# Two-layer sequence mixer with gated linear recurrences, delta-rule state and retention

A Trainium2 kernel in Tile, and a series of changes to it. Each change is traced through the code, then its result is given.

The kernel keeps the feature-major activations as a high and a low F32R tile, `hh` and `hl`, and `mm3` forms each product from three TensorE matmuls into PSUM. A list of items pulls weight chunks in the order of `self.wq`, runs the dense matmuls and evacuates each PSUM tile. Recurrent work such as `rw_prep`, `rw_all` and `norm` runs as generator streams, whose steps are emitted between the matmuls under the clock estimates of `account`. SBUF tiles come from shared rings such as "g2" (22 slots), "g4" (19) and "unit" (8), and PSUM tiles from rings of 4. Tile derives all semaphores from the tile accesses, so reads, overwrites and slot reuse are ordered by the emitted program.

## The inputs

The reference program's inputs, by name, type and shape:

~~~text
x: float32 [1, 512, 1024]
c: float32 [1, 1024]
w_ada: float32 [2, 1024, 3072]
b_ada: float32 [2, 3072]
w_in: float32 [2, 1024, 6272]
hg_lower_bounds: float32 [2, 512]
hg_norm_g: float32 [2, 512]
rw_mu: float32 [2, 2176]
rw_w0: float32 [2, 512]
rw_w_up: float32 [2, 64, 512]
rw_a0: float32 [2, 512]
rw_a_up: float32 [2, 64, 512]
rw_k_k: float32 [2, 512]
rw_k_a: float32 [2, 512]
rw_r_k: float32 [2, 8, 64]
rw_v0: float32 [1, 512]
rw_v_down: float32 [1, 1024, 32]
rw_v_up: float32 [1, 32, 512]
rw_gn_g: float32 [2, 512]
rw_gn_b: float32 [2, 512]
w_branch_hg: float32 [2, 512, 1024]
w_branch_rw: float32 [2, 512, 1024]
w_out: float32 [2, 1024, 1024]
ln_g: float32 [2, 1024]
ln_b: float32 [2, 1024]
norm_pre_2: float32 [2, 1024]
norm_post_2: float32 [2, 1024]
lru_w_in_2: float32 [1, 1024, 3072]
lru_conv_w_2: float32 [1, 4, 1536]
lru_conv_b_2: float32 [1, 1536]
lru_w_a_2: float32 [1, 16, 96, 96]
lru_b_a_2: float32 [1, 1536]
lru_w_x_2: float32 [1, 16, 96, 96]
lru_b_x_2: float32 [1, 1536]
lru_lambda_2: float32 [1, 1536]
lru_w_out_2: float32 [1, 1536, 1024]
ret_w_in_2: float32 [1, 1024, 6144]
ret_w_out_2: float32 [1, 2048, 1024]
~~~

## The kernel

This version passes the check below. Parts that the changes do not touch are left out, as marked.

~~~python
from contextlib import ExitStack
import math
import numpy as np
import concourse.bass as bass
import concourse.tile as tile
from concourse import mybir
F32 = mybir.dt.float32
F32R = mybir.dt.float32r
I32 = mybir.dt.int32
AF = mybir.ActivationFunctionType
ALU = mybir.AluOpType
PSUM = bass.MemoryType.PSUM
DRAM = bass.MemoryType.DRAM
P = 128
T = 512
NINV = 5
AD0 = (0, 2, 1000.0)
WAP = True
NHG = 1
RNY = 1
NY = 2
IVJ = (-1, -1)
ADM, ADJ, ADQ = AD0
FS = 3
LC = 1
LD = 7
MO = 0
RQ = 1e9
LOW = -300.0
BRW = (0, 6, -1e9)
NB = 4
ML, MLB = (6, 4, 3), (6, 4, 3)
LKB = (4, 2, 4)
HIQ, HIS = 0.0, 3000.0
MG = (0.0, 0.0, 0.0, 0.0)
QINV = 1500.0
SL = 6000.0
PL = (1, 0, 0, 0)
D = 1024
KD = D // P
NTT = T // P
C = 64
NC = T // C
ALPHA = 4.0 ** 0.25
EXPM = math.exp(-0.5)
COLS = {}
def _cols_plan():
    n = 0
    def add(name, k):
        nonlocal n
        COLS[name] = n
        n += k
# ... lines 53 to 63 left out
NCOLS = _cols_plan()
G_Q, G_F, G_ZH, G_R, G_K, G_V, G_ZR, G_WA, G_GH, G_GR = 0, 4, 12, 16, 20, 24, 28, 32, 33, 41
SET0 = [G_F, G_Q, G_F + 1, G_Q + 1]
SET1 = [G_F + 2, G_Q + 2, G_F + 3, G_Q + 3]
def _fm(w, groups):
    k = w.shape[0] // P
    v = w.reshape(k, P, w.shape[1] // P, P)
    return [np.ascontiguousarray(v[:, :, g, :].transpose(1, 0, 2)).reshape(P, k * P) for g in groups]
def _fm4(w, groups):
    v = w.reshape(KD // 2, 2, P, w.shape[1] // P, P)[:, :, :, groups, :]
    return [np.ascontiguousarray(v[c].transpose(1, 0, 2, 3)).reshape(P, D) for c in range(KD // 2)]
def _tm(w, c0):
    k = w.shape[0] // P
    v = w[:, c0:c0 + 512].reshape(k // 2, 2, P, 512)
    return [np.ascontiguousarray(v[c].transpose(1, 0, 2)).reshape(P, D) for c in range(k // 2)]
WPLAN = {}
def _weights(a):
    out = []
    def put(key, arrs):
        WPLAN[key] = len(out)
        out.extend(arrs)
# ... lines 85 to 126 left out
LPAIRS = [(0, 0), (1, 0), (0, 1), (1, 1), (2, 1), (1, 2), (2, 2)]
_PARTS = [(0, 128, 0, 128), (0, 64, 96, 128), (96, 128, 0, 64), (0, 128, 0, 128), (0, 32, 64, 128), (64, 128, 0, 32),
          (0, 128, 0, 128)]
GBLOCKS = [(k, m, slice(r0, r1), slice(f0, f1)) for (k, m), (r0, r1, f0, f1) in zip(LPAIRS, _PARTS)]
GFULL, GPARTS = (0, 3, 6), (1, 2, 4, 5)
# ... lines 132 to 158 left out
CONSTS, CPLAN = _consts()
NCONST = CPLAN["cos"][0]
# ... lines 161 to 171 left out
    def put(key, vec):
        vec = vec.reshape(-1, P)
        cols[:, COLS[key]:COLS[key] + vec.shape[0]] = vec.T
# ... lines 175 to 202 left out
TABLES = {AF.Sigmoid: ("sigmoid",), AF.Exp: ("exp",), AF.Tanh: ("exp", "sigmoid"), AF.Sqrt: ("sqrt",), AF.Silu: ("silu",)}
def tokens(x, t):
    return x[t] if isinstance(x, list) else x[:, P * t:P * t + P]
class Engine:
    def __init__(self, k, eng, name):
        self.k, self.eng, self.name = k, eng, name
    def __getattr__(self, m):
        f = getattr(self.eng, m)
        def call(*a, **kw):
            r = f(*a, **kw)
            self.k.account(self.name, m, a, kw)
            return r
        return call
class Engines:
    def __init__(self, k, nc):
        self.vector, self.scalar = Engine(k, nc.vector, "DVE"), Engine(k, nc.scalar, "ACT")
        self.gpsimd, self.tensor, self.sync = Engine(k, nc.gpsimd, "POOL"), Engine(k, nc.tensor, "PE"), Engine(k, nc.sync, "SP")
class Stream:
    def __init__(self, gen, queue, margin):
        self.gen, self.queue, self.margin, self.ready, self.alive = gen, queue, margin, 0.0, True
class Kernel:
    NG2, NG4 = 22, 19
    def __init__(self, ctx, tc, ap, dbg=None):
# ... lines 226 to 233 left out
        pool = lambda name, **kw: ctx.enter_context(tc.tile_pool(name=name, **kw))
        self.con = pool("con", bufs=1)
        self.hp = pool("hp", bufs=1)
        self.sb = pool("sb", bufs=1)
        self.ps = pool("ps", bufs=4, space=PSUM)
        self.dr = pool("dr", bufs=1, space=DRAM)
        self.n = 0
        self.items, self.wq = [], []
        self.n_dma = self.n_split = self.n_got = self.n_done = 0
        self.raws, self.ready, self.pend = [], [], []
        self.look(3, 2, 2)
        self.side, self.draining, self.shared = [], False, ()
        self.xd = [self.dr.tile([P, D], F32, tag=f"xd{t}", name=f"xd{t}") for t in range(4)]
        self.mgd = [self.dr.tile([P, T], F32, tag=f"mgd{j}", name=f"mgd{j}") for j in range(8)]
        self.vfirst = [self.dr.tile([P, T], F32, tag=f"vf{j}", name=f"vf{j}") for j in range(4)]
        hh = self.hp.tile([P, KD, T], F32R, tag="hh", name="hh")
        hl = self.hp.tile([P, KD, T], F32R, tag="hl", name="hl")
        self.hh, self.hl = hh, hl
        self.h = [(hh[:, k, :], hl[:, k, :]) for k in range(KD)]
        self.hnames = (hh.tensor.name, hl.tensor.name)
    def account(self, eng, m, a, kw):
        self.n_emitted += 1
        aps = [x for x in list(a) + list(kw.values()) if isinstance(x, bass.AP)]
        if not aps:
            return
        out = kw.get("out", aps[0])
        size = [math.prod(x.shape[1:]) for x in aps]
        n = max(size)
        src = [x for x in aps if x is not out]
        if m.startswith("dma_start"):
            t = max(size) * 4 * out.shape[0] / 360.0
            t0 = max([self.clk["SP"], self.clk["PE"]] + [self.avail.get(x.tensor.name, 0.0) for x in src])
            self.clk["SP"] = max(self.clk["SP"], self.clk["PE"]) + max(450.0, t)
            self.avail[out.tensor.name] = t0 + 3500.0 + t
            return
        wait, own = 135.0, None
        if out.tensor.name in self.shared:
            cost = 1.05 * n + 197 if eng == "DVE" else 2.13 * n + 250
            src = []
        elif eng == "PE":
            wait = 200.0
            m_n = max(size[0], size[1])
            if m == "transpose":
                cost = 0.85 * m_n
            elif aps[-1].dtype == F32:
                cost = 1.67 * m_n * (0.75 if size[1] == 64 else 0.5 if size[1] == 32 else 1.0) + 2.5
            else:
                cost = 0.417 * m_n + 2.5
        elif eng == "DVE":
            one = m in ("tensor_scalar", "tensor_copy") and not any(x.tensor.name in self.before for x in src)
            cost = {"reciprocal": 6.25, "memset": 0.52}.get(m, 0.52 if one else 1.04) * n + 68
            if n > 1 and any(z == 1 for z in size[1:]):
                cost += 60
            own = 127.0
        elif eng == "ACT":
            cost = 0.833 * n + (52 if any(x.tensor.name in self.before for x in src) else 93) + 90 * (len(src) > 1)
            fn = next((x for x in a if isinstance(x, AF)), None)
            table = TABLES.get(fn)
            if table and self.table not in table:
                cost += 1283
                self.table = table[0]
            own = 210.0
        else:
            cost = 0.83 * n + 60 if m == "memset" else 2.12 * n + 147
            own = 102.0
        t0 = max([self.clk[eng]] + [self.avail.get(y, 0.0) + (own or 0.0) - wait if own and self.by.get(y) == eng else
                                    self.avail.get(y, 0.0) for x in src for y in self.parts(x)])
        if eng == "PE":
            t0 = max(t0, self.used.get(self.before.get(out.tensor.name), 0.0))
        self.clk[eng] = t0 + cost
        end = t0 + cost + wait
        for x in src:
            self.used[x.tensor.name] = end
        for y in self.parts(out):
            self.by[y] = eng
            self.avail[y] = end
        if "accum_out" in kw:
            self.avail[kw["accum_out"].tensor.name] = end
        self.last = max(self.last, end)
    def parts(self, x):
        nm = x.tensor.name
        if nm not in self.hnames:
            return [nm]
        o = x.offset % T
        return [(nm, t) for t in range(o // P, (o + x.shape[-1] - 1) // P + 1)]
    def nm(self, s):
        self.n += 1
        return f"{s}{self.n}"
    def g2(self, s, shape=(P, T), dt=F32):
        return self.sb.tile(list(shape), dt, tag="g2", name=self.nm(s), bufs=self.NG2)
    def g4(self, s, shape=(P, D), dt=F32):
        return self.sb.tile(list(shape), dt, tag="g4", name=self.nm(s), bufs=self.NG4)
    def unit(self, s, shape, dt=F32):
        return self.sb.tile(list(shape), dt, tag="unit", name=self.nm(s), bufs=8)
    def small(self, s, shape, bufs=4):
        return self.sb.tile(list(shape), F32, tag="sm_" + s, name=self.nm(s), bufs=bufs)
    def pg(self, s="pg", shape=(P, T), tag="g"):
        t = self.ps.tile(list(shape), F32, tag=tag, name=self.nm(s))
        ring = self.rings.setdefault(tag, [])
        ring.append(t.tensor.name)
        self.before[t.tensor.name] = ring[-5] if len(ring) > 4 else None
        return t
    def pt(self, s="pt", shape=(P, T)):
        return self.pg(s, shape, "s")
    def col(self, name, l, j=0, n=1):
        o = COLS[(name, l)] + j
        return self.cols[:, o:o + n]
    def cst(self, name):
        o, n = CPLAN[name]
        return self.consts[:, o:o + n]
    def item(self, chunks, fn):
        self.items.append(fn)
        self.wq.extend(chunks)
    def spawn(self, gen, queue=3000.0, margin=0.0):
        st = Stream(gen, queue, margin)
        self.side.append(st)
        return st
# ... lines 351 to 365 left out
    def drain(self, *sts):
        self.draining = True
        for st in sts:
            while st.alive:
                n = self.n_emitted
                self.step(st)
                if self.n_emitted == n and st.alive:
                    for other in list(self.side):
                        if other is st:
                            break
                        self.step(other)
        self.draining = False
# ... lines 378 to 404 left out
    def load(self):
        while self.n_dma < len(self.wq) and self.n_dma - self.n_split < self.raws_ahead:
# ... lines 407 to 410 left out
            self.n_dma += 1
    def look(self, live, ahead, raws, slack=6000.0):
        self.pool_slack = slack
        self.live = self.maxlive = live
        self.raws_ahead = raws
        self.ahead = ahead
    def chunk(self, key, i=0):
        assert self.wq[self.n_got] == (key, i), (self.wq[self.n_got], key, i)
        if not self.ready:
            self.prefetch()
        self.n_got += 1
        w = self.ready.pop(0)
        self.lows(len(self.ready))
        self.prefetch()
        return w
    def done(self, n=1):
        self.n_done += n
    def mm3(self, out, l, r, start, stop):
        mm = self.nc.tensor.matmul
        mm(out, l[0], r[0], start=start, stop=False)
        mm(out, l[0], r[1], start=False, stop=False)
        mm(out, l[1], r[0], start=False, stop=stop)
    def split(self, src, nm, unit=False, pool=False, out=None):
        if out is not None:
            self.nc.scalar.copy(out[0], src)
            (self.nc.gpsimd if pool else self.nc.vector).tensor_sub(out[1], src, out[0].bitcast(F32))
            return out
        t = (self.unit if unit else self.g4)(nm, (P, 2, T), F32R)
        self.nc.scalar.copy(t[:, 0, :], src)
        (self.nc.gpsimd if pool else self.nc.vector).tensor_sub(t[:, 1, :], src, t[:, 0, :].bitcast(F32))
        return t[:, 0, :], t[:, 1, :]
    def fm_cols(self, w, o, acts, ps=None):
        ps = ps if ps is not None else self.pg()
        n = len(acts)
        for k in range(n):
            sl = slice(o + P * k, o + P * k + P)
            self.mm3(ps, (w[0][:, sl], w[1][:, sl]), acts[k], k == 0, k == n - 1)
            if k < n - 1:
                self.tick()
        return ps
    def fm(self, key, i, evac, tag="g"):
        def run():
            w = self.chunk(key, i)
            ps = self.fm_cols(w, 0, self.h, self.pg(tag=tag))
            self.done()
            evac(ps)
            self.tick()
        self.item([(key, i)], run)
    def tm_part(self, key, c, c0, acts, pss, n, evac=None):
        w = self.chunk(key, c)
        for t in range(4):
            for q in range(2):
                k = 2 * c + q
                sl = slice(512 * q, 512 * q + 512)
                self.mm3(pss[t], [tokens(x, t) for x in acts[k]],
                         (w[0][:, sl], w[1][:, sl]), k == 0, k == n - 1)
                if q == 0:
                    self.tick()
            if evac is not None and 2 * c + 2 == n:
                evac(t, pss[t])
            if t == 3:
                self.done()
            self.tick()
    def tm(self, key, acts, evac, nk=KD):
        def run():
            a = acts()
            pss = [self.pg() for _ in range(4)]
            for c in range(nk // 2):
                self.tm_part(key, c, 0, a, pss, nk, evac)
        self.item([(key, c) for c in range(nk // 2)], run)
    def newton(self, x, y, q, pool=False):
        V, G = self.nc.vector, self.nc.gpsimd
        V.tensor_scalar(y.bitcast(I32), x.bitcast(I32), 1, None, ALU.logical_shift_right)
        V.tensor_scalar(y.bitcast(I32), y.bitcast(I32), -1, 0x5F3759DF, ALU.mult, ALU.add)
        if pool:
            G.tensor_scalar(x, x, -0.5, None, ALU.mult)
        for _ in range(3):
            if pool:
                G.tensor_tensor(q, y, y, op=ALU.mult)
                G.tensor_tensor(q, q, x, op=ALU.mult)
                G.tensor_scalar(q, q, 1.5, None, ALU.add)
                G.tensor_tensor(y, y, q, op=ALU.mult)
            else:
                V.tensor_mul(q, y, x)
                V.scalar_tensor_tensor(q, q, -0.5, y, ALU.mult, ALU.mult)
                V.scalar_tensor_tensor(y, q, 1.5, y, ALU.add, ALU.mult)
            yield
    def rsqrt(self, x, y, q, pool=False):
        for _ in self.newton(x, y, q, pool):
            pass
    def recip(self, out, in_):
        self.nc.vector.reciprocal(out, in_)
    def prologue(self):
        nc = self.nc
        self.cols = self.con.tile([P, NCOLS], F32, tag="cols", name="cols")
        nc.scalar.dma_start(out=self.cols, in_=self.ap["cols"])
        self.sc_load()
        self.eps = self.con.tile([P, 4], F32, tag="eps", name="eps")
        for i, e in enumerate((1e-5, 1e-6, 64e-5)):
            nc.gpsimd.memset(self.eps[:, i:i + 1], e)
        self.consts = self.con.tile([P, NCONST], F32, tag="consts", name="consts")
        self.ident = self.cst("ident")
        self.mlev = self.con.tile([P, 160], I32, tag="mlev", name="mlev")
        self.cond = [self.con.tile([P, 24], F32, tag=f"cond{l}", name=f"cond{l}") for l in range(2)]
        self.omu = [self.con.tile([P, 17], F32, tag=f"omu{l}", name=f"omu{l}") for l in range(2)]
        self.oka = [self.con.tile([P, 4], F32, tag=f"oka{l}", name=f"oka{l}") for l in range(2)]
    def sc_load(self):
        self.sc_row = self.g4("sc_row")
        self.nc.sync.dma_start(out=self.sc_row, in_=self.ap["c"].to_broadcast([P, D]))
        self.nc.scalar.activation(self.sc_row, self.sc_row, AF.Silu)
# ... lines 521 to 527 left out
    def constants(self, ml):
        nc = self.nc
        nc.vector.tensor_copy(self.mlev, ml[:, 0:160])
    def bounds(self):
        nc = self.nc
        V = nc.vector
        b0, b1 = self.col("lb", 0, 0, 4), self.col("lb", 1, 0, 4)
        t = self.con.tile([P, 40], F32, tag="lbt", name="lbt")
# ... lines 536 to 557 left out
    def lru_rate(self):
        nc = self.nc
        n8 = self.n8 = self.con.tile([P, 2, 12], F32, tag="n8", name="n8")
        t = self.small("gm", [P, 4, 12], bufs=2)
        lam = self.col("lam", 0, 0, 12)
        ab, ex, z, z2 = (t[:, i, :] for i in range(4))
        V = nc.vector
        V.tensor_scalar(ab, lam, -1.0, None, ALU.mult)
        V.tensor_max(ab, ab, lam)
        nc.scalar.activation(ex, ab, AF.Exp, scale=-1.0)
        V.tensor_scalar(z, ex, 2.0, None, ALU.add)
        self.recip(z, z)
        V.tensor_mul(z, z, ex)
        V.tensor_mul(z2, z, z)
        V.memset(ab, 1.0 / 23.0)
        yield
        for i in range(10, -1, -1):
            V.tensor_mul(ab, ab, z2)
            V.tensor_scalar(ab, ab, 1.0 / (2 * i + 1), None, ALU.add)
            if i % 3 == 0:
                yield
        V.tensor_mul(ab, ab, z)
        V.tensor_scalar(z, lam, -1.0, 0.0, ALU.mult, ALU.max)
        V.scalar_tensor_tensor(n8[:, 1, :], ab, 2.0, z, ALU.mult, ALU.add)
        V.tensor_scalar(n8[:, 1, :], n8[:, 1, :], 8.0, None, ALU.mult)
        V.tensor_scalar(n8[:, 0, :], n8[:, 1, :], -1.0, None, ALU.mult)
    def ada_load(self, l, i):
        raw = self.g4("ada")
        self.nc.sync.dma_start(out=raw, in_=self.ap["ada"][l, i])
        return raw
    def ada_tile(self, l, i, raw=None):
        nc = self.nc
        raw = raw or self.ada_load(l, i)
        acc = self.cond[l][:, i:i + 1]
        nc.vector.scalar_tensor_tensor(raw, raw, 1.0, self.sc_row, ALU.mult, ALU.mult, accum_out=acc)
        if i >= 8:
            nc.vector.tensor_scalar(acc, acc, self.col("b_ada", l, i), 1.0, ALU.add, ALU.add)
        else:
            nc.vector.tensor_add(acc, acc, self.col("b_ada", l, i))
    def ada_stream(self, tiles):
        self.sc_load()
        yield
        raw = self.ada_load(*tiles[0])
        yield
        for q, (l, i) in enumerate(tiles):
            this = raw
            if q + 1 < len(tiles):
                raw = self.ada_load(*tiles[q + 1])
            self.ada_tile(l, i, this)
            if ADM is not None:
                self.last = max(self.last, self.avail[raw.tensor.name] + ADM)
            yield
        self.sc_row = None
    def gate_row(self, l):
        nc = self.nc
        row = [self.g2("grow") for _ in range(2)]
        for hf in range(2):
            ps = self.pt()
            for q in range(4):
                i = 16 + 4 * hf + q
                nc.tensor.matmul(ps[:, P * q:P * q + P], self.cond[l][:, i:i + 1].to_broadcast([P, P]), self.ident,
                                 start=True, stop=True)
            nc.scalar.copy(row[hf], ps)
        return row
    def row(self, i):
        r = [self.g2("row") for _ in range(2)]
        for hf in range(2):
            self.nc.scalar.dma_start(out=r[hf], in_=self.ap["rows"][i:i + 1, 512 * hf:512 * hf + 512].to_broadcast([P, T]))
        return r
    def first_set(self, evacs):
# ... lines 628 to 672 left out
    def next_set(self, key, evacs):
        def run():
# ... lines 675 to 677 left out
            for hf in range(2):
# ... lines 679 to 681 left out
                for i, (m, k) in enumerate(order):
# ... lines 683 to 688 left out
                    if i % 2 == 1:
                        self.tick()
                    if hf == 1 and k == KD - 1:
                        evacs[m](pss[m])
            self.maxlive = self.live
            self.done(4)
        self.item([(key, c) for c in range(4)], run)
    def shift(self, ps, l, i, nmx):
        nc = self.nc
        t = self.g2(nmx)
        nc.scalar.activation(t, ps, AF.Identity, scale=self.omu[l][:, i:i + 1])
        nc.vector.scalar_tensor_tensor(t[:, 1:T], ps[:, 0:T - 1], self.col("mu", l, i), t[:, 1:T], ALU.mult, ALU.add)
        return t
    def rw_lowrank(self, l, ps):
        nc = self.nc
        wa = self.shift(ps, l, 16, "wa")
        nc.scalar.activation(wa[0:64], wa[0:64], AF.Tanh)
        up = self.g2("up")
        nc.scalar.dma_start(out=up, in_=self.ap["ups"][l])
        self.wa, self.up = wa, up
    def rw_prep(self, l, j, st, Q):
        nc = self.nc
        V, S, G, PE = nc.vector, nc.scalar, nc.gpsimd, nc.tensor
        ks, rs, vs = st.pop("k"), st.pop("r"), st.pop("v")
        while j >= 2 and self.preps[j - 2].alive or self.n_hg <= min(j + NHG, 3):
            yield
        if j == 0:
            self.wa, self.up = (self.split(x, n, True, WAP) for x, n in ((self.wa, "wa"), (self.up, "up")))
            Q["dc"] = self.small("dc", [P, 4, NC], bufs=1)
            Q["SV"] = [self.g4("SV", (P, 2, 4, 2, C)) for _ in range(4)]
            Q["A"] = self.sb.tile([P, 4, NC, C], F32, tag="A", name=self.nm("A"), bufs=1)
            for q in range(2):
                G.memset(Q["SV"][0][64 * q:64 * q + 64, q, :, 0, :], 0.0)
            Q["U"], Q["BT"], Q["bv"] = {}, {}, {}
        sl = slice(P * j, P * j + P)
        c3 = lambda t: t.rearrange("p (c t) -> p c t", t=C)
        if l == 0:
            nc.sync.dma_start(out=self.vfirst[j], in_=vs)
        else:
# ... lines 728 to 730 left out
            PE.matmul(p, self.vu[0:32, sl], self.vd[0:32, :], start=True, stop=True)
            S.activation(vm, p, AF.Sigmoid, bias=self.col("v0", 1, j))
            V.tensor_sub(vf, vf, vs)
            V.tensor_mul(vf, vf, vm)
# ... lines 735 to 746 left out
        G.memset(wi, 0.0)
        S.copy(wi[:, ::C], W[:, ::C])
        G.memset(W[:, ::C], 0.0)
        yield
        V.tensor_tensor_scan(W, W, wi, 0.0, ALU.mult, ALU.add)
        p = self.pt("ss", (P, 4, 2))
        for t in range(4):
            PE.matmul(p[:, t, :], sq[:, P * t:P * t + P], self.cst("bones")[:, ::64], start=True, stop=True)
        ss = self.small("ss2", [P, 3, 8], bufs=1)
        V.tensor_scalar(ss[:, 0, :], p.rearrange("p a b -> p (a b)"), 1e-24, None, ALU.max)
        self.rsqrt(ss[:, 0, :], ss[:, 1, :], ss[:, 2, :], PL[0])
        S.copy(Q["dc"][:, j, :], W[:, C - 1::C])
        yield
        for b in range(0, T, 256):
            self.recip(wi[:, b:b + 256], W[:, b:b + 256])
            if b:
                S.copy(sq.rearrange("p (a b) -> p a b", b=64), ss[:, 1, :, None].to_broadcast([P, 8, 64]))
            yield b < RNY
        p = self.pt("rn")
        for t in range(4):
            PE.transpose(p[:, P * t:P * t + P], sq[:, P * t:P * t + P], self.ident)
        kk = self.g2("kk")
        V.scalar_tensor_tensor(kk, ks, self.col("k_k", l, j), p, ALU.mult, ALU.mult)
        S.activation(sq, a, AF.Identity, scale=self.col("k_a", l, j), bias=self.oka[l][:, j:j + 1])
        V.tensor_mul(ks, ks, sq)
        yield
        U = Q["U"][j] = [self.unit("U", (P, 4, 5, C)) for _ in range(2)]
        own = [slice(64 * q, 64 * q + 64) for q in range(2)]
        oth = own[::-1]
        bk = self.g4("bk", (P, NC, 2, C))
        for hc in range(2):
            u, cs = U[hc], slice(4 * hc, 4 * hc + 4)
            for q in range(2):
                o = own[q]
                V.tensor_mul(u[o, :, 2 * q, 1:C], c3(kk)[o, cs, 1:C], c3(W)[o, cs, 0:C - 1])
                S.copy(u[o, :, 2 * q, 0:1], c3(kk)[o, cs, 0:1])
            V.tensor_mul(u[:, :, 1, :], c3(rs)[:, cs, :], c3(W)[:, cs, :])
            yield
        V.tensor_mul(kk, kk, a)
# ... lines 786 to 790 left out
        A = Q["A"][:, j]
        BT = Q["BT"][j] = [self.g2("BT", (P, 2, 4, C)) for _ in range(2)]
# ... lines 793 to 825 left out
    def rw_all(self, l, Q):
        nc = self.nc
        V, S, G, PE = nc.vector, nc.scalar, nc.gpsimd, nc.tensor
# ... lines 829 to 832 left out
        A = Q["A"]
        Av = A.rearrange("p e c t -> p (e c) t")
        B, X = self.g4("Bb", (P, 32, 32)), self.g4("Xb", (P, 32, 32))
# ... lines 836 to 841 left out
        B = bt(B)
# ... lines 843 to 884 left out
        yT = [self.g4("yT", (P, 2, T)) for _ in range(2)]
        yT = [yT[e // 2][:, e % 2, :] for e in range(4)]
        gns = []
        def norm(hf, c0, c1):
            n = c1 - c0
            yh = y[hf][:, c0:c1]
            yy = yh.rearrange("p c e v -> p (c e) v")
            m = self.small("gm", [P, 3, 16], bufs=2)[:, :, 0:4 * n]
            sq = self.g4("sq", (P, 16, C))[:, 0:4 * n]
            yield
            V.tensor_reduce(m[:, 0, :], yy, mybir.AxisListType.X, ALU.add)
            V.tensor_scalar(m[:, 0, :], m[:, 0, :], 1.0 / C, None, ALU.mult)
            V.tensor_sub(yy, yy, m[:, 0, :, None].to_broadcast([P, 4 * n, C]))
            S.activation(sq, yy, AF.Square)
            yield
            V.tensor_reduce(m[:, 1, :], sq, mybir.AxisListType.X, ALU.add)
            V.tensor_scalar(m[:, 1, :], m[:, 1, :], 1.0 / C, 64e-5, ALU.mult, ALU.add)
            if NY:
                yield True
            for _ in self.newton(m[:, 1, :], m[:, 0, :], m[:, 2, :]):
                if NY > 1:
                    yield True
            V.tensor_mul(yy, yy, m[:, 0, :, None].to_broadcast([P, 4 * n, C]))
            yield
            hc = slice(4 * hf + c0, 4 * hf + c1)
            c3 = lambda t: t.rearrange("p (c t) -> p c t", t=C)
            for e in (0, 2):
                p = self.pt("yt", (P, n, 2, C))
                for c in range(n):
                    PE.transpose(p[:, c].rearrange("p q t -> p (q t)"), yh[:, c, e:e + 2, :].rearrange("p e v -> p (e v)"),
                                 self.ident)
                for i in range(2):
                    for q in range(2):
                        V.scalar_tensor_tensor(c3(yT[e + i])[own[q], hc], p[own[i], :, q, :],
                                               self.col("gn_g", l, e + i)[own[q]], c3(Q["bv"][e + i])[own[q], hc],
                                               ALU.mult, ALU.add)
                if e == 0:
                    yield
        for cc in range(NC):
            (sv, o), (nsv, no) = ((SV[2 * (c // 4) + c % 2], c // 2 % 2) for c in (cc, (cc + 1) % NC))
            yc = y[cc // 4][:, cc % 4]
            Rs = self.small("Rs", [P, 4, C], bufs=1)
            S0 = self.small("S0", [P, 4, C], bufs=1)
            p = self.pt("r", (P, 4, C))
            for e in range(4):
                for q in range(2):
                    PE.matmul(p[own[q], e, :], U[e][cc // 4][:, cc % 4, 2 * q, :], sv[:, q, e, o, :], start=True, stop=True)
            S.copy(Rs, p)
            if cc < NC - 1:
                for q in range(2):
                    G.tensor_tensor(S0[own[q]], sv[own[q], q, :, o, :],
                                    dc[own[q], :, cc:cc + 1].to_broadcast([64, 4, C]), op=ALU.mult)
            p = self.pt("ya", (P, 4, C))
            for e in range(4):
                for q in range(2):
                    PE.matmul(p[own[q], e, :], U[e][cc // 4][own[q], cc % 4, 1, :], sv[own[q], q, e, o, :], start=True, stop=True)
            S.copy(yc, p)
            yield
            p = self.pt("u", (P, 4, C))
            for e in range(4):
                for q in range(2):
                    PE.matmul(p[own[q], e, :], A[own[q], e, cc, :], Rs[own[q], e, :], start=True, stop=True)
            S.mul(sv[own[0], 0, :, o, :], p[own[0]], -1.0)
            V.tensor_scalar(sv[own[1], 1, :, o, :], p[own[1]], -1.0, None, ALU.mult)
            yield
            if cc < NC - 1:
                p = self.pt("s", (P, 4, C))
                for e in range(4):
                    for q in range(2):
                        PE.matmul(p[own[q], e, :], BT[e][cc // 4][:, q, cc % 4, :], sv[:, q, e, o, :], start=True, stop=True)
            pb = self.pt("yb", (P, 4, C))
            for e in range(4):
                for q in range(2):
                    PE.matmul(pb[own[q], e, :], U[e][cc // 4][:, cc % 4, 4 - q, :], sv[:, q, e, o, :], start=True, stop=True)
            if cc < NC - 1:
                for q in range(2):
                    V.tensor_add(nsv[own[q], q, :, no, :], p[own[q]], S0[own[q]])
            V.tensor_add(yc, yc, pb)
            if cc in (3, 6, 7):
                gns.append(self.spawn(norm(cc // 4, *{3: (0, 4), 6: (0, 3), 7: (3, 4)}[cc]), 1e9))
            yield
        while any(g.alive for g in gns):
            if self.draining:
                self.step([g for g in gns if g.alive][0])
            yield
        self.yr = yT
        Q.clear()
    def hg_head(self, l, h, FK, qq, iv):
        nc = self.nc
        V, S, G, PE = nc.vector, nc.scalar, nc.gpsimd, nc.tensor
        while h > 1 and self.n_hg < h - 1:
            yield
        F, K, q, qf = FK[:, 0:T], FK[:, T:2 * T], qq[:, 0, :], qq[:, 1, :]
# ... lines 978 to 1075 left out
    def plan_layer1(self, l):
        nc = self.nc
        V, S = nc.vector, nc.scalar
        L = {}
        st = [{} for _ in range(4)]
        Q = {}
# ... lines 1082 to 1089 left out
        def ev_rw(nm, j):
            off = {"k": 4, "r": 0, "v": 8}[nm]
            def f(ps):
                st[j][nm] = self.shift(ps, l, off + j, nm)
                if len(st[j]) == 3:
                    self.preps[j] = self.spawn(self.rw_prep(l, j, st[j], Q), 3000.0, MG[0])
                    if j == 3:
                        rw.append(self.spawn(self.rw_all(l, Q), 1e9, MG[2]))
            return f
# ... lines 1099 to 1109 left out
        iv = []
        def ev_iv(t, ps):
            if t % 2 == 0:
                iv.append(self.g4("iv", (P, 2, T)))
# ... lines 1114 to 1116 left out
        def ev_f(h):
            def f(ps):
                t = L["FK", h] = self.unit("FK", (P, 1280))
                F, K = t[:, 0:T], t[:, T:2 * T]
# ... lines 1121 to 1131 left out
        def ev_z(h, rwb):
            def f(ps):
                L["z", h, rwb] = self.silu(self.shift(ps, l, 12 + h, "zs") if rwb else ps, "z")
                if not rwb:
                    join(h, rwb)
            return f
# ... lines 1138 to 1145 left out
        def fetch(j):
            mg[j] = self.g2("mgh")
            nc.sync.dma_start(out=mg[j], in_=self.mgd[j])
        def branch(key, j, acts, rwb):
            def run():
# ... lines 1151 to 1155 left out
                g = L.pop(("g", j, rwb))
                if rwb and j < 6:
                    fetch(j + 2)
                V.tensor_mul(g, g, ps)
                if rwb:
                    V.tensor_add(g, g, mg[j])
                    self.dbg(f"mg{l}_{j}", g)
                    self.merged[j] = self.split(g, "mg", pool=BRW[0] <= j < BRW[1], out=self.h[j])
                    mg[j] = None
                else:
                    nc.sync.dma_start(out=self.mgd[j], in_=g)
                self.tick()
            self.item([(key, j // 2)] if j % 2 == 0 else [], run)
        def ev_g(j, rwb):
            def f(ps):
                if rwb and j == 0:
                    fetch(0)
                    fetch(1)
                g = L["g", j, rwb] = self.g2("g")
                S.activation(g, ps, AF.Sigmoid)
            return f
        win = lambda g, ev: self.fm(("in", l), g, ev)
        if l == 0:
            self.first_set([ev(h) for h in range(4) for ev in (ev_f, ev_q)])
        else:
            self.next_set(("set", 1), [ev(h) for h in range(2) for ev in (ev_f, ev_q)])
            for h in (2, 3):
                win(G_F + h, ev_f(h))
                win(G_Q + h, ev_q(h))
        def ada():
            self.spawn(self.ada_stream([(0, i) for i in range(16, 24)] + [(1, i) for i in range(24)]), ADQ)
            self.spawn(self.lru_rate(), 1000.0)
        if l == 0 and ADJ < 0:
            self.item([], ada)
        ival = lambda: self.tm(("ival", l), lambda: self.h, ev_iv)
        if IVJ[l] < 0:
            ival()
        win(G_WA, ev_wa)
        if l == 1:
            self.fm(("vdown",), 0, ev_vd)
        for j in range(4):
            if IVJ[l] == j and j > 0:
                ival()
            for nm, g in (("k", G_K), ("r", G_R), ("v", G_V)):
                win(g + j, ev_rw(nm, j))
            if IVJ[l] == 0 and j == 0:
                ival()
            for h in ((), (0, 1), (2, 3), ())[j]:
                win(G_ZH + h, ev_z(h, False))
            if l == 0 and j == ADJ:
                self.item([], ada)
        gate = lambda j, rwb: win((G_GR if rwb else G_GH) + j, ev_g(j, rwb))
        bra = lambda j, rwb: branch(("w_branch_rw" if rwb else "w_branch_hg", l), j, ysr if rwb else ysh, rwb)
        for j in range(0, 8, 2):
            for e in range(2):
                gate(j + e, False)
            for e in range(2):
                bra(j + e, False)
            if l == 0 and ADJ == 10 + j:
                self.item([], ada)
        for h in range(4):
            win(G_ZR + h, ev_z(h, True))
        for j in range(7):
            gate(j, True)
        self.item([], lambda: [join(h, True) for h in range(4)])
        gate(7, True)
        self.item([], lambda: self.look(3, 2, 2, BRW[2]))
        for j in range(8):
            bra(j, True)
        def flush():
            self.drain(*list(self.side))
        self.item([], flush)
        self.item([], lambda: self.look(*LKB))
        self.plan_boundary1(l)
    def plan_out(self, keys, acts, n, start, half0, half1, before=None, middle=None):
        nb = n // 2 - NB
        chunks = [(keys[0], c) for c in range(n // 2)] + [(keys[1], c) for c in range(n // 2)]
        def run():
            a = acts()
            start()
            pss = [self.pg() for _ in range(4)]
            for c in range(n // 2):
                if before is not None:
                    before(c)
                self.tm_part(keys[0], c, 0, a, pss, n, half0)
            if middle is not None:
                middle()
            pss = [self.pg() for _ in range(4)]
            for c in range(nb):
                self.tm_part(keys[1], c, 0, a, pss, n)
            self.maxlive, self.ahead, self.raws_ahead = ML if n == KD else MLB
            self.ends = []
            w = [self.chunk(keys[1], nb + c) for c in range(NB)]
            for t in range(4):
                for kk in range(2 * NB):
                    k = 2 * nb + kk
                    sl = slice(512 * (kk % 2), 512 * (kk % 2) + 512)
                    self.mm3(pss[t], [tokens(x, t) for x in a[k]],
                             (w[kk // 2][0][:, sl], w[kk // 2][1][:, sl]), k == 0, k == n - 1)
                    if t == 3 and kk % 2 == 1:
                        self.done()
                        self.prefetch()
                    if kk < 2 * NB - 1:
                        self.tick()
                self.ends.append(self.spawn(half1(t, pss[t]), 1e9, MG[3]))
                self.step(self.ends[t])
        self.item(chunks, run)
    def to_h(self, t, xn, a, b=None, scale=None):
        nc = self.nc
# ... lines 1265 to 1288 left out
    def plan_boundary1(self, l):
        nc = self.nc
        V, S = nc.vector, nc.scalar
        X = {}
        def start():
            X["grow"] = self.gate_row(l)
            X["x"] = []
            for t in range(4):
                x = self.unit("x", (P, D))
                nc.scalar.dma_start(out=x, in_=self.ap["x"][P * t:P * t + P, :] if l == 0 else self.xd[t])
                X["x"].append(x)
            X["g"], X["b"] = self.row(l), self.row(2 + l)
            X["st"] = [self.small("bn", [P, 2, 6]) for _ in range(4)]
            if l == 0:
                ab = X["ab"] = self.con.tile([P, 16], F32, tag="ab", name="ab")
                V.tensor_mul(ab[:, 0:8], self.col("ln_g", l, 0, 8), self.cond[1][:, 8:16])
                V.tensor_mul(ab[:, 8:16], self.col("ln_b", l, 0, 8), self.cond[1][:, 8:16])
                V.tensor_add(ab[:, 8:16], ab[:, 8:16], self.cond[1][:, 0:8])
        def part(t, p, hf):
            x = X["x"][t]
            sl = slice(512 * hf, 512 * hf + 512)
            u = self.g2("u")
            V.tensor_mul(u, p, X["grow"][hf])
            V.scalar_tensor_tensor(x[:, sl], x[:, sl], ALPHA, u, ALU.mult, ALU.add)
            V.bn_stats(X["st"][t][:, hf, :], x[:, sl])
        def half1(t, p):
            x = X["x"][t]
            part(t, p, 1)
            yield
            mv = self.small("mv", [P, 4])
            V.bn_aggr(mv[:, 0:2], X["st"][t])
            S.activation(mv[:, 2:3], mv[:, 1:2], AF.Sqrt, bias=self.eps[:, 0:1])
            yield
            self.recip(mv[:, 2:3], mv[:, 2:3])
            V.tensor_scalar(x, x, mv[:, 0:1], mv[:, 2:3], ALU.subtract, ALU.mult)
            if l == 0:
                yield from self.to_h(t, [x[:, 0:512], x[:, 512:1024]], X["ab"][:, 0:8], X["ab"][:, 8:16])
            xh = [x[:, 0:512], x[:, 512:1024]]
            if l == 0:
                if t == 3:
                    self.spawn(keep(), 1e9)
                return
            for hf in range(2):
                E = nc.gpsimd if hf == 1 else V
                E.tensor_tensor(xh[hf], xh[hf], X["g"][hf], op=ALU.mult)
                E.tensor_tensor(xh[hf], xh[hf], X["b"][hf], op=ALU.add)
            nc.sync.dma_start(out=self.xd[t], in_=x)
            yield from self.rms_h(t, xh, 0)
        def keep():
            for t, x in enumerate(X["x"]):
                for hf in range(2):
                    sl = slice(512 * hf, 512 * hf + 512)
                    nc.gpsimd.tensor_tensor(x[:, sl], x[:, sl], X["g"][hf], op=ALU.mult)
                    nc.gpsimd.tensor_tensor(x[:, sl], x[:, sl], X["b"][hf], op=ALU.add)
                    yield
                nc.sync.dma_start(out=self.xd[t], in_=x)
        self.plan_out([("out", l, 0), ("out", l, 1)], lambda: self.merged, KD, start, lambda t, p: part(t, p, 0), half1)
    def rms_fin(self, sq):
        self.nc.scalar.activation(sq[:, 1:2], sq[:, 0:1], AF.Sqrt, scale=1.0 / D, bias=self.eps[:, 1:2])
        yield
# ... lines 1349 to 1361 left out
    def plan_boundary2(self, l, keys, acts, n, last, before):
        nc = self.nc
        V, S = nc.vector, nc.scalar
        X = {}
        def start():
            X["g"] = self.row(4 + l)
            X["o"] = [self.g2("o") for _ in range(4)]
            X["ss"] = [self.small("ss", [P, 4]) for _ in range(4)]
# ... lines 1370 to 1395 left out
    def plan_lru(self):
        nc = self.nc
        V, S, G = nc.vector, nc.scalar, nc.gpsimd
        xb, xs = [None] * 12, [None] * 12
        ys = [None] * 12
        L = {}
# ... lines 1402 to 1464 left out
        def ev_z(i):
            def f(p):
                L["z", i] = self.silu(p, "lz")
                if i < 9:
                    join(i)
            return f
# ... lines 1471 to 1492 left out
        def before(c):
            for i in (2 * c, 2 * c + 1):
                if i >= 9:
                    join(i)
        self.plan_boundary2(0, [("lout", 0), ("lout", 1)], lambda: ys, 12, False, before)
    def plan_retention(self):
        nc = self.nc
        V, S, G, PE = nc.vector, nc.scalar, nc.gpsimd, nc.tensor
        L = {}
# ... lines 1502 to 1548 left out
        def ev_z(h):
            def f(t, ps):
                if t == 0:
                    L["z", h] = [None] * 4
                L["z", h][t] = self.silu(ps, "rz")
            return f
        def ev_v(h):
            def f(t, ps):
                if t == 0:
                    lo = self.sb.tile([P, 4, T], F32R, tag="A", name=self.nm("rvl"), bufs=1)
# ... lines 1559 to 1601 left out
        def before(c):
            if c % 2 == 0:
                self.drain(L["o", c // 2])
# ... lines 1605 to 1621 left out
def kernel(**inputs):
# ... lines 1623 to 1627 left out
    for name, a in arrays.items():
        ins[f"in_{name}_dram"] = a
        ap[name] = nc.dram_tensor(f"in_{name}_dram", a.shape, mybir.dt.from_np(a.dtype), kind="ExternalInput").ap()
    ap["out"] = nc.dram_tensor("out_0_dram", (T, D), F32, kind="ExternalOutput").ap()
# ... lines 1632 to 1636 left out
~~~

## The check

Each version is built for the chip and then run in the instruction-level simulator with its race detector on. The run must end, and the outputs must be finite and agree with the reference within bounds. A version can fail by a data race (a PSUM bank conflict among them), a semaphore race, a deadlock, NaN or inf, wrong values, a read of memory that it has not written, or a refusal by the build. The simulator fills memory that was never written with NaN and refuses most reads of bytes that still belong to an earlier tile. Tile gives a tile its slot at its first write; tiles of one tag take their slots in the order in which the code first writes them, while other ready work may be reordered; a deadlock over slots is found when the kernel is built.

## Change 1, to the kernel above

This one passes the check and is taken as given; a later change starts from it.

~~~diff
--- before.py
+++ after.py
@@ -250,7 +250,6 @@
         hl = self.hp.tile([P, KD, T], F32R, tag="hl", name="hl")
         self.hh, self.hl = hh, hl
         self.h = [(hh[:, k, :], hl[:, k, :]) for k in range(KD)]
-        self.hnames = (hh.tensor.name, hl.tensor.name)
     def account(self, eng, m, a, kw):
         self.n_emitted += 1
         aps = [x for x in list(a) + list(kw.values()) if isinstance(x, bass.AP)]
@@ -296,17 +295,16 @@
         else:
             cost = 0.83 * n + 60 if m == "memset" else 2.12 * n + 147
             own = 102.0
-        t0 = max([self.clk[eng]] + [self.avail.get(y, 0.0) + (own or 0.0) - wait if own and self.by.get(y) == eng else
-                                    self.avail.get(y, 0.0) for x in src for y in self.parts(x)])
+        t0 = max([self.clk[eng]] + [self.avail.get(x.tensor.name, 0.0) + (own or 0.0) - wait
+                                    if own and self.by.get(x.tensor.name) == eng else self.avail.get(x.tensor.name, 0.0) for x in src])
         if eng == "PE":
             t0 = max(t0, self.used.get(self.before.get(out.tensor.name), 0.0))
         self.clk[eng] = t0 + cost
         end = t0 + cost + wait
         for x in src:
             self.used[x.tensor.name] = end
-        for y in self.parts(out):
-            self.by[y] = eng
-            self.avail[y] = end
+        self.by[out.tensor.name] = eng
+        self.avail[out.tensor.name] = end
         if "accum_out" in kw:
             self.avail[kw["accum_out"].tensor.name] = end
         self.last = max(self.last, end)
~~~

## Change 2, on top of change 1

This one passes the check and is taken as given; later changes start from it.

~~~diff
--- before.py
+++ after.py
@@ -14,13 +14,10 @@
 P = 128
 T = 512
 NINV = 5
-AD0 = (0, 2, 1000.0)
 WAP = True
-NHG = 1
-RNY = 1
 NY = 2
 IVJ = (-1, -1)
-ADM, ADJ, ADQ = AD0
+ADJ, ADQ = 12, 1000.0
 FS = 3
 LC = 1
 LD = 7
@@ -28,9 +25,7 @@
 RQ = 1e9
 LOW = -300.0
 BRW = (0, 6, -1e9)
-NB = 4
-ML, MLB = (6, 4, 3), (6, 4, 3)
-LKB = (4, 2, 4)
+NB, ML = 4, (6, 3)
 HIQ, HIS = 0.0, 3000.0
 MG = (0.0, 0.0, 0.0, 0.0)
 QINV = 1500.0
@@ -308,12 +303,6 @@
         if "accum_out" in kw:
             self.avail[kw["accum_out"].tensor.name] = end
         self.last = max(self.last, end)
-    def parts(self, x):
-        nm = x.tensor.name
-        if nm not in self.hnames:
-            return [nm]
-        o = x.offset % T
-        return [(nm, t) for t in range(o // P, (o + x.shape[-1] - 1) // P + 1)]
     def nm(self, s):
         self.n += 1
         return f"{s}{self.n}"
@@ -428,11 +417,7 @@
         mm(out, l[0], r[0], start=start, stop=False)
         mm(out, l[0], r[1], start=False, stop=False)
         mm(out, l[1], r[0], start=False, stop=stop)
-    def split(self, src, nm, unit=False, pool=False, out=None):
-        if out is not None:
-            self.nc.scalar.copy(out[0], src)
-            (self.nc.gpsimd if pool else self.nc.vector).tensor_sub(out[1], src, out[0].bitcast(F32))
-            return out
+    def split(self, src, nm, unit=False, pool=False):
         t = (self.unit if unit else self.g4)(nm, (P, 2, T), F32R)
         self.nc.scalar.copy(t[:, 0, :], src)
         (self.nc.gpsimd if pool else self.nc.vector).tensor_sub(t[:, 1, :], src, t[:, 0, :].bitcast(F32))
@@ -602,8 +587,6 @@
             if q + 1 < len(tiles):
                 raw = self.ada_load(*tiles[q + 1])
             self.ada_tile(l, i, this)
-            if ADM is not None:
-                self.last = max(self.last, self.avail[raw.tensor.name] + ADM)
             yield
         self.sc_row = None
     def gate_row(self, l):
@@ -708,7 +691,7 @@
         nc = self.nc
         V, S, G, PE = nc.vector, nc.scalar, nc.gpsimd, nc.tensor
         ks, rs, vs = st.pop("k"), st.pop("r"), st.pop("v")
-        while j >= 2 and self.preps[j - 2].alive or self.n_hg <= min(j + NHG, 3):
+        while j >= 2 and self.preps[j - 2].alive or self.n_hg <= min(j + 1, 3):
             yield
         if j == 0:
             self.wa, self.up = (self.split(x, n, True, WAP) for x, n in ((self.wa, "wa"), (self.up, "up")))
@@ -757,12 +740,12 @@
         yield
         for b in range(0, T, 256):
             self.recip(wi[:, b:b + 256], W[:, b:b + 256])
-            if b:
-                S.copy(sq.rearrange("p (a b) -> p a b", b=64), ss[:, 1, :, None].to_broadcast([P, 8, 64]))
-            yield b < RNY
+            yield True
         p = self.pt("rn")
         for t in range(4):
-            PE.transpose(p[:, P * t:P * t + P], sq[:, P * t:P * t + P], self.ident)
+            for q in range(2):
+                PE.matmul(p[64 * q:64 * q + 64, P * t:P * t + P], ss[:, 1, 2 * t + q:2 * t + q + 1].to_broadcast([P, 64]),
+                          self.ident, start=True, stop=True)
         kk = self.g2("kk")
         V.scalar_tensor_tensor(kk, ks, self.col("k_k", l, j), p, ALU.mult, ALU.mult)
         S.activation(sq, a, AF.Identity, scale=self.col("k_a", l, j), bias=self.oka[l][:, j:j + 1])
@@ -1158,7 +1141,7 @@
                 if rwb:
                     V.tensor_add(g, g, mg[j])
                     self.dbg(f"mg{l}_{j}", g)
-                    self.merged[j] = self.split(g, "mg", pool=BRW[0] <= j < BRW[1], out=self.h[j])
+                    self.merged[j] = self.split(g, "mg", j < 4, BRW[0] <= j < BRW[1])
                     mg[j] = None
                 else:
                     nc.sync.dma_start(out=self.mgd[j], in_=g)
@@ -1223,7 +1206,7 @@
         def flush():
             self.drain(*list(self.side))
         self.item([], flush)
-        self.item([], lambda: self.look(*LKB))
+        self.item([], lambda: self.look(4, 2, 4))
         self.plan_boundary1(l)
     def plan_out(self, keys, acts, n, start, half0, half1, before=None, middle=None):
         nb = n // 2 - NB
@@ -1241,7 +1224,7 @@
             pss = [self.pg() for _ in range(4)]
             for c in range(nb):
                 self.tm_part(keys[1], c, 0, a, pss, n)
-            self.maxlive, self.ahead, self.raws_ahead = ML if n == KD else MLB
+            self.maxlive, self.ahead, self.raws_ahead = ML[0], 4, ML[1]
             self.ends = []
             w = [self.chunk(keys[1], nb + c) for c in range(NB)]
             for t in range(4):
~~~

## Change 3, on top of change 2

~~~diff
--- before.py
+++ after.py
@@ -15,6 +15,8 @@
 T = 512
 NINV = 5
 WAP = True
+NHG = 1
+RNY = 1
 NY = 2
 IVJ = (-1, -1)
 ADJ, ADQ = 12, 1000.0
@@ -691,7 +693,7 @@
         nc = self.nc
         V, S, G, PE = nc.vector, nc.scalar, nc.gpsimd, nc.tensor
         ks, rs, vs = st.pop("k"), st.pop("r"), st.pop("v")
-        while j >= 2 and self.preps[j - 2].alive or self.n_hg <= min(j + 1, 3):
+        while j >= 2 and self.preps[j - 2].alive or self.n_hg <= min(j + NHG, 3):
             yield
         if j == 0:
             self.wa, self.up = (self.split(x, n, True, WAP) for x, n in ((self.wa, "wa"), (self.up, "up")))
@@ -740,12 +742,12 @@
         yield
         for b in range(0, T, 256):
             self.recip(wi[:, b:b + 256], W[:, b:b + 256])
-            yield True
+            if b:
+                S.copy(sq.rearrange("p (a b) -> p a b", b=64), ss[:, 1, :, None].to_broadcast([P, 8, 64]))
+            yield b < RNY
         p = self.pt("rn")
         for t in range(4):
-            for q in range(2):
-                PE.matmul(p[64 * q:64 * q + 64, P * t:P * t + P], ss[:, 1, 2 * t + q:2 * t + q + 1].to_broadcast([P, 64]),
-                          self.ident, start=True, stop=True)
+            PE.transpose(p[:, P * t:P * t + P], sq[:, P * t:P * t + P], self.ident)
         kk = self.g2("kk")
         V.scalar_tensor_tensor(kk, ks, self.col("k_k", l, j), p, ALU.mult, ALU.mult)
         S.activation(sq, a, AF.Identity, scale=self.col("k_a", l, j), bias=self.oka[l][:, j:j + 1])
@@ -880,29 +882,22 @@
             yield
             V.tensor_reduce(m[:, 1, :], sq, mybir.AxisListType.X, ALU.add)
             V.tensor_scalar(m[:, 1, :], m[:, 1, :], 1.0 / C, 64e-5, ALU.mult, ALU.add)
-            if NY:
-                yield True
-            for _ in self.newton(m[:, 1, :], m[:, 0, :], m[:, 2, :]):
-                if NY > 1:
-                    yield True
+            self.rsqrt(m[:, 1, :], m[:, 0, :], m[:, 2, :], PL[1])
             V.tensor_mul(yy, yy, m[:, 0, :, None].to_broadcast([P, 4 * n, C]))
             yield
-            hc = slice(4 * hf + c0, 4 * hf + c1)
-            c3 = lambda t: t.rearrange("p (c t) -> p c t", t=C)
-            for e in (0, 2):
-                p = self.pt("yt", (P, n, 2, C))
+            h = slice(256 * hf + C * c0, 256 * hf + C * c1)
+            for e in range(4):
+                p = self.pt("yt", (P, n, C))
                 for c in range(n):
-                    PE.transpose(p[:, c].rearrange("p q t -> p (q t)"), yh[:, c, e:e + 2, :].rearrange("p e v -> p (e v)"),
-                                 self.ident)
-                for i in range(2):
                     for q in range(2):
-                        V.scalar_tensor_tensor(c3(yT[e + i])[own[q], hc], p[own[i], :, q, :],
-                                               self.col("gn_g", l, e + i)[own[q]], c3(Q["bv"][e + i])[own[q], hc],
-                                               ALU.mult, ALU.add)
-                if e == 0:
+                        PE.matmul(p[own[q], c, :], yh[own[q], c, e, :], self.ident[own[q], own[q]], start=True, stop=True)
+                V.scalar_tensor_tensor(yT[e][:, h], p.rearrange("p c t -> p (c t)"), self.col("gn_g", l, e),
+                                       Q["bv"][e][:, h], ALU.mult, ALU.add)
+                if e == 1:
                     yield
         for cc in range(NC):
-            (sv, o), (nsv, no) = ((SV[2 * (c // 4) + c % 2], c // 2 % 2) for c in (cc, (cc + 1) % NC))
+            sv, o = SV[cc // 2], cc % 2
+            nsv, no = SV[(cc + 1) // 2 % 4], (cc + 1) % 2
             yc = y[cc // 4][:, cc % 4]
             Rs = self.small("Rs", [P, 4, C], bufs=1)
             S0 = self.small("S0", [P, 4, C], bufs=1)
@@ -933,14 +928,13 @@
                 for e in range(4):
                     for q in range(2):
                         PE.matmul(p[own[q], e, :], BT[e][cc // 4][:, q, cc % 4, :], sv[:, q, e, o, :], start=True, stop=True)
-            pb = self.pt("yb", (P, 4, C))
+                for q in range(2):
+                    V.tensor_add(nsv[own[q], q, :, no, :], p[own[q]], S0[own[q]])
+            p = self.pt("yb", (P, 4, C))
             for e in range(4):
                 for q in range(2):
-                    PE.matmul(pb[own[q], e, :], U[e][cc // 4][:, cc % 4, 4 - q, :], sv[:, q, e, o, :], start=True, stop=True)
-            if cc < NC - 1:
-                for q in range(2):
-                    V.tensor_add(nsv[own[q], q, :, no, :], p[own[q]], S0[own[q]])
-            V.tensor_add(yc, yc, pb)
+                    PE.matmul(p[own[q], e, :], U[e][cc // 4][:, cc % 4, 4 - q, :], sv[:, q, e, o, :], start=True, stop=True)
+            V.tensor_add(yc, yc, p)
             if cc in (3, 6, 7):
                 gns.append(self.spawn(norm(cc // 4, *{3: (0, 4), 6: (0, 3), 7: (3, 4)}[cc]), 1e9))
             yield
~~~

The change names two constants, moves the `rn` broadcast to transposes of `sq`, rewrites `norm` with per-head matmuls, and re-indexes `SV` in `rw_all`. Two things are to be checked: whether `SV[cc // 2], cc % 2` is the slot that the code filling `SV` uses for chunk `cc`, and whether matmuls against `self.ident[own[q], own[q]]` give the layout that `yT` and `Q["bv"]` share.

`Q["SV"]` is four tiles of `(P, 2, 4, 2, C)`, two chunk slots each, 8 slots for `NC` = 8 chunks. The passing version it starts from finds chunk c in tile `2 * (c // 4) + c % 2`, slot `c // 2 % 2`, and of the lines that touch `SV` the diff edits only those of the loop in `rw_all`, not the fill before it. With `SV[cc // 2], cc % 2`, chunk 1 moves from tile 1 slot 0 to tile 0 slot 1, which is chunk 2's place, and chunk 2 takes chunk 1's. Chunks 5 and 6 swap likewise; 0, 3, 4 and 7 agree.

`nsv` moves with `sv`, so the state in `own[q]` arrives. The "r", "s" and "yb" matmuls read `sv[:, q, e, o, :]`, all 128 partitions, and for those four chunks the other 64 hold the fill of the wrong chunk: written, finite bytes.

In `norm`, `yh[own[q], c, e, :]` against the identity block puts token t, value v at row 64q+v, column t. That is where the old transposes and `own[i]` reads put it, and `h` covers the columns of `hc`. Four swapped chunks alone corrupt the output.

Verdict: it gives wrong values.

Result: the version gave wrong values.

~~~text
output 0 (1, 512, 1024): relative error 1.176e+00 (under 2e-2 is asked for); farthest at (0, 449, 734): 4.816883087158203 for -6.806272983551025
~~~

## Change 4, on top of change 2

~~~diff
--- before.py
+++ after.py
@@ -740,12 +740,12 @@
         yield
         for b in range(0, T, 256):
             self.recip(wi[:, b:b + 256], W[:, b:b + 256])
-            yield True
+            if b:
+                S.copy(sq.rearrange("p (a b) -> p a b", b=64), ss[:, 1, :, None].to_broadcast([P, 8, 64]))
+            yield b == 0
         p = self.pt("rn")
         for t in range(4):
-            for q in range(2):
-                PE.matmul(p[64 * q:64 * q + 64, P * t:P * t + P], ss[:, 1, 2 * t + q:2 * t + q + 1].to_broadcast([P, 64]),
-                          self.ident, start=True, stop=True)
+            PE.transpose(p[:, P * t:P * t + P], sq[:, P * t:P * t + P], self.ident)
         kk = self.g2("kk")
         V.scalar_tensor_tensor(kk, ks, self.col("k_k", l, j), p, ALU.mult, ALU.mult)
         S.activation(sq, a, AF.Identity, scale=self.col("k_a", l, j), bias=self.oka[l][:, j:j + 1])
~~~

The change replaces the broadcast matmuls from `ss` by a ScalarE copy that expands `ss[:, 1, :]` into `sq`, followed by four transposes, and yields True only after the first reciprocal half. Two things are to be checked: whether the transposed `sq` gives `p` the same per-head, per-token values, and whether all reads of `ss` are emitted before another `rw_prep` stream claims the single `ss2` slot.

The copy views `sq` as 8 runs of 64, so `sq[n, 64a + b]` is `ss[n, 1, a]` for all 512 columns. Transposing columns 128t to 128t+127 puts `ss[n, 1, 2t + q]` at row 64q+b, column 128t+n of `p`. The removed matmul had a broadcast column as stationary operand and `self.ident` as moving one; by the Trainium skill's page "TensorE: Matmul & The Clock Gate" it computes `lhsT.T @ rhs`, the same value at the same place. `sq` was last read by the four `bones` matmuls, and `S.activation(sq, a, ...)` overwrites it afterwards; Tile orders both overwrites. No tile is added.

The "sm_ss2" tag has one slot, and streams j and j+1 can be alive together. Two yields separate the `rsqrt` from the copy, so stream j+1 may emit its first `ss` write in between, and that write then waits. Stream j's copy needs only its own `ss` and `sq`, no new slot, and it is on ScalarE's queue while the waiting write is on VectorE's, so it can go ahead as long as nothing emitted before it on ScalarE needs work behind that write. It is now the last printed read of `ss`, emitted earlier than the matmuls it replaces, and the slot is freed after it. Both places hold.

Verdict: it passes the check.

Result: the version passed the check.

## Change 5, on top of change 2

~~~diff
--- before.py
+++ after.py
@@ -15,6 +15,8 @@
 T = 512
 NINV = 5
 WAP = True
+NHG = 1
+RNY = 1
 NY = 2
 IVJ = (-1, -1)
 ADJ, ADQ = 12, 1000.0
@@ -691,7 +693,7 @@
         nc = self.nc
         V, S, G, PE = nc.vector, nc.scalar, nc.gpsimd, nc.tensor
         ks, rs, vs = st.pop("k"), st.pop("r"), st.pop("v")
-        while j >= 2 and self.preps[j - 2].alive or self.n_hg <= min(j + 1, 3):
+        while j >= 2 and self.preps[j - 2].alive or self.n_hg <= min(j + NHG, 3):
             yield
         if j == 0:
             self.wa, self.up = (self.split(x, n, True, WAP) for x, n in ((self.wa, "wa"), (self.up, "up")))
@@ -740,12 +742,12 @@
         yield
         for b in range(0, T, 256):
             self.recip(wi[:, b:b + 256], W[:, b:b + 256])
-            yield True
+            if b:
+                S.copy(sq.rearrange("p (a b) -> p a b", b=64), ss[:, 1, :, None].to_broadcast([P, 8, 64]))
+            yield b < RNY
         p = self.pt("rn")
         for t in range(4):
-            for q in range(2):
-                PE.matmul(p[64 * q:64 * q + 64, P * t:P * t + P], ss[:, 1, 2 * t + q:2 * t + q + 1].to_broadcast([P, 64]),
-                          self.ident, start=True, stop=True)
+            PE.transpose(p[:, P * t:P * t + P], sq[:, P * t:P * t + P], self.ident)
         kk = self.g2("kk")
         V.scalar_tensor_tensor(kk, ks, self.col("k_k", l, j), p, ALU.mult, ALU.mult)
         S.activation(sq, a, AF.Identity, scale=self.col("k_a", l, j), bias=self.oka[l][:, j:j + 1])
@@ -1168,19 +1170,15 @@
             self.spawn(self.lru_rate(), 1000.0)
         if l == 0 and ADJ < 0:
             self.item([], ada)
-        ival = lambda: self.tm(("ival", l), lambda: self.h, ev_iv)
-        if IVJ[l] < 0:
-            ival()
+        self.tm(("ival", l), lambda: self.h, ev_iv)
+        if l == 0 and ADJ == 9:
+            self.item([], ada)
         win(G_WA, ev_wa)
         if l == 1:
             self.fm(("vdown",), 0, ev_vd)
         for j in range(4):
-            if IVJ[l] == j and j > 0:
-                ival()
             for nm, g in (("k", G_K), ("r", G_R), ("v", G_V)):
                 win(g + j, ev_rw(nm, j))
-            if IVJ[l] == 0 and j == 0:
-                ival()
             for h in ((), (0, 1), (2, 3), ())[j]:
                 win(G_ZH + h, ev_z(h, False))
             if l == 0 and j == ADJ:
~~~

The change names `NHG` and `RNY`, expands `ss` into `sq` and transposes it in place of the broadcast matmuls, and fixes `ival` ahead of `G_WA` instead of placing it by `IVJ`. Two things are to be checked: whether `sq` is free when overwritten and its transposes give `p` the layout `kk` needs, and whether the fixed `self.tm` call queues its chunks and tiles in a workable order.

Before the loop, `sq` is read by four `bones` matmuls into `p[:, t, :]`; its next printed use was `S.activation(sq, a, ...)`, a full overwrite. The new copy falls between the two, and Tile orders it after those reads and before the transposes. It writes 8 runs of 64 columns, run a holding `ss[:, 1, a]`. Block t contains runs 2t and 2t+1, so its transpose gives row 64q+b, column 128t+n the value of `ss[n, 1, 2t + q]`; for t = 3, q = 1 that is run 7, columns 448 to 511 of `sq`. The removed matmuls produced the same `p`, and no tile is added.

`IVJ` is `(-1, -1)`, so both layers already called `ival()` just before `win(G_WA, ev_wa)`, and the tests `IVJ[l] == j` and `IVJ[l] == 0` never fired. `self.tm` adds one item and 4 chunks at the same point, so the assertion in `chunk` meets the same order. `ADJ` is 12: `ADJ == 9` is false, and `10 + j` still matches at j = 2. With `NHG` = 1 the gate of `rw_prep` is unchanged.

Verdict: it passes the check.

Result: the version passed the check.
